# A change to a kernel

A Trainium2 kernel in Tile. Each change is traced through the code before it is run; then its result is given, and at the end why.

## The inputs

From the reference program:

~~~python
D_MODEL = 1024
BATCH = 1
SEQ = 2048
DEPTH = 1
DEC_BATCH = 8
DEC_SEQ = 8
PAST_LEN = 16384
PAGE_SIZE = 128
MIX_W = D_MODEL
CONV_W = MIX_W // 2
RWKV_W = MIX_W - CONV_W
HEAD_DIM = 64
N_HEADS_RWKV = RWKV_W // HEAD_DIM
N_CONV_GROUPS = CONV_W // HEAD_DIM
CONV_K = 3
DECAY_LORA = 64
A_LORA = 64
CONV_COLS = 4 * CONV_W
RWKV_COLS = 4 * RWKV_W + DECAY_LORA + A_LORA
IN_COLS = CONV_COLS + RWKV_COLS
RMS_EPS = 1e-6
GN_EPS = 64e-5
DECAY_SCALE = math.exp(-0.5)
kernel_name = "hybrid_shortconv_rwkv7_decode_step"
_first_inputs = setup_inputs
_narrow_inputs = setup_inputs
_drawn_inputs = setup_inputs
def setup_inputs(seed: int = 0) -> dict:
    key = jax.random.key(seed)
    ks = jax.random.split(key, 24)
    f = jnp.float32
    nrm = lambda i, shape, s: jax.random.normal(ks[i], shape, f) * s
    return {
        "x_prompt": nrm(0, (BATCH, SEQ, D_MODEL), 1.0),
        "x_sample": nrm(1, (DEC_BATCH, DEC_SEQ, D_MODEL), 1.0),
        "state_conv": nrm(2, (DEPTH, DEC_BATCH, CONV_K - 1, CONV_W), 1.0),
        "state_shift": nrm(3, (DEPTH, DEC_BATCH, D_MODEL), 1.0),
        "state_wkv": nrm(4, (DEPTH, DEC_BATCH, N_HEADS_RWKV, HEAD_DIM, HEAD_DIM), 0.5),
        "norm_g": 1.0 + nrm(5, (DEPTH, D_MODEL), 0.02),
        "w_in": nrm(6, (DEPTH, D_MODEL, IN_COLS), D_MODEL ** -0.5),
        "mu_shift": jax.random.uniform(ks[7], (DEPTH, RWKV_COLS), f, 0.0, 1.0),
        "conv_w": nrm(8, (DEPTH, CONV_K, CONV_W), CONV_K ** -0.5),
        "w_dec2": nrm(9, (DEPTH, DECAY_LORA, RWKV_W), 0.1),
        "w0": nrm(10, (DEPTH, RWKV_W), 0.5) + 1.0,
        "w_a2": nrm(11, (DEPTH, A_LORA, RWKV_W), 0.1),
        "a0": nrm(12, (DEPTH, RWKV_W), 0.1),
        "k_k": 0.85 + nrm(13, (DEPTH, RWKV_W), 0.05),
        "k_a": 1.0 + nrm(14, (DEPTH, RWKV_W), 0.05),
        "r_k": nrm(15, (DEPTH, N_HEADS_RWKV, HEAD_DIM), 0.1),
        "lnx_g": 1.0 + nrm(16, (DEPTH, RWKV_W), 0.02),
        "lnx_b": nrm(17, (DEPTH, RWKV_W), 0.02),
        "w_out": nrm(18, (DEPTH, MIX_W, D_MODEL), MIX_W ** -0.5),
        "final_norm_g": 1.0 + nrm(19, (D_MODEL,), 0.02),
    }
def setup_inputs(seed=0):
    import zlib
    import numpy as np
    out = dict(_first_inputs(seed))
    spreads = {}
    factors = {}
    for name, (base, spread) in spreads.items():
        noise = np.random.default_rng([zlib.crc32(name.encode()), seed]).standard_normal(out[name].shape)
        drawn = base * np.exp(spread * noise) if base else spread * noise
        out[name] = __import__('jax').numpy.asarray(drawn.astype(out[name].dtype))
    for name, factor in factors.items():
        out[name] = (out[name] * factor).astype(out[name].dtype)
    return out
def setup_inputs(seed=0):
    out = dict(_narrow_inputs(seed))
    wider = {'k_k': 6.25, 'lnx_g': 10.43, 'lnx_b': 11.02, 'final_norm_g': 3.19}
    for name, times in wider.items():
        mean = out[name].mean()
        out[name] = (mean + times * (out[name] - mean)).astype(out[name].dtype)
    return out
def setup_inputs(seed=0):
    import zlib
    import numpy as np
    out = dict(_drawn_inputs(seed))
    spreads = {}
    factors = {}
    for name, (base, spread) in spreads.items():
        noise = np.random.default_rng([zlib.crc32(name.encode()), seed]).standard_normal(out[name].shape)
        drawn = base * np.exp(spread * noise) if base else spread * noise
        out[name] = __import__('jax').numpy.asarray(drawn.astype(out[name].dtype))
    for name, factor in factors.items():
        out[name] = (out[name] * factor).astype(out[name].dtype)
    return out
~~~

## The kernel

This version passes the check below. Parts that the changes do not touch are left out, as marked.

~~~python
import math
from contextlib import ExitStack
import concourse.bass as bass
import concourse.tile as tile
from concourse import mybir
from concourse._compat import with_exitstack
F32 = mybir.dt.float32
F32R = mybir.dt.float32r
BF16 = mybir.dt.bfloat16
I32 = mybir.dt.int32
AF = mybir.ActivationFunctionType
ALU = mybir.AluOpType
PSUM = bass.MemoryType.PSUM
DRAM = bass.MemoryType.DRAM
D = 1024
CW = 512
HD = 64
KT = D // 128
SEQ = 2048
NB, NS = 8, 8
SAMP = NB * NS
NPAIR = 4
CH = 64
HALF = SEQ // 2
CONV_COLS = 4 * CW
DS = math.exp(-0.5)
RMS_EPS = 1e-6
GN_EPS = 64e-5
MAGIC = float(0x5F3759DF)
TW = 388
C_ID, C_MASK, C_SMASK, C_BONES, C_HSEL, C_SCM, C_SCS, C_BM = 0, 128, 256, 384, 512, 514, 898, 962
NCONST = 970
P_MU, P_KK, P_KA, P_RK, P_LG, P_LB, P_W0, P_A0, P_CW = 0, 17, 21, 25, 29, 33, 37, 41, 45
NPRM = 57
# ... lines 35 to 55 left out
class Blk:
    def __init__(self, i, cols, c0, np_, p0, samp, base):
        self.i, self.cols, self.c0, self.np, self.p0, self.samp = i, cols, c0, np_, p0, samp
        self.o = base + p0
        self.t0 = 0 if samp else self.o
        self.nt = np_ + (SAMP if samp else 0)
        self.ch0 = p0 // CH
        self.nch = np_ // CH
def half_blocks(hf):
    if hf == 0:
        return [Blk(0, 330, 74, 256, 0, True, SAMP), Blk(1, 384, 0, 384, 256, False, SAMP),
                Blk(2, 384, 0, 384, 640, False, SAMP)]
    return [Blk(0, 256, 0, 256, 0, False, 0), Blk(1, 384, 0, 384, 256, False, 0),
            Blk(2, 384, 0, 384, 640, False, 0)]
@with_exitstack
def trunk_kernel(ctx, tc, I, O):
    nc = tc.nc
    act, dve, pe, pool, sync = nc.scalar, nc.vector, nc.tensor, nc.gpsimd, nc.sync
    pools = {}
    for nm in ("const", "xn", "w", "half", "pair", "tmp", "small", "ch"):
        pools[nm] = ctx.enter_context(tc.tile_pool(name=nm, bufs=1))
    psum = ctx.enter_context(tc.tile_pool(name="psum", bufs=1, space=PSUM))
    dram = ctx.enter_context(tc.tile_pool(name="dram", bufs=1, space=DRAM))
    cnt = [0]
    def T(pool, shape, tag, bufs=1, dt=F32):
        cnt[0] += 1
        return pools[pool].tile(shape, dt, tag=tag, bufs=bufs, name=f"{tag}_{cnt[0]}")
    def PS(shape, tag, bufs):
        cnt[0] += 1
        return psum.tile(shape, F32, tag=tag, bufs=bufs, name=f"{tag}_{cnt[0]}")
    def AX(shape):
        return PS(shape, "ax", 2)
    def CX(shape):
        return PS(shape, "cx", 1)
    def tmp():
        return T("tmp", [128, TW], "t", 7)
    def copy(out, in_, scale=1.0, bias=0.0):
        act.activation(out=out, in_=in_, func=AF.Copy, scale=scale, bias=bias)
    def stt(out, in0, scalar, in1, op0=ALU.mult, op1=ALU.mult, eng=dve):
        eng.scalar_tensor_tensor(out=out, in0=in0, scalar=scalar, in1=in1, op0=op0, op1=op1)
    def tt(out, in0, in1, op):
        dve.tensor_tensor(out=out, in0=in0, in1=in1, op=op)
    def mul(out, in0, in1):
        tt(out, in0, in1, ALU.mult)
    def mm(out, lhsT, rhs, start=True, stop=True):
        pe.matmul(out, lhsT=lhsT, rhs=rhs, start=start, stop=stop)
    yd = [[dram.tile([D, bl.nt], F32, name=f"yd{hf}{bl.i}") for bl in half_blocks(hf)] for hf in range(2)]
    cst = T("const", [128, NCONST], "cst")
    sync.dma_start(out=cst, in_=I["consts"])
    ident = cst[:, C_ID:C_ID + 128]
    bones = cst[:, C_BONES:C_BONES + 128]
    hsel = cst[:, C_HSEL:C_HSEL + 2]
    bmask = cst[:, C_BM:C_BM + 8]
    def rowtile():
        return T("half", [128, HALF + SAMP], "la", 1)[:, :D]
    prm = T("const", [128, NPRM], "prm")
    act.dma_start(out=prm, in_=I["params"])
    wda = T("const", [128, CW], "wda")
    act.dma_start(out=wda, in_=I["w_da"])
    stc = T("const", [128, 4, 16], "stc")
    act.dma_start(out=stc, in_=I["state_conv"])
    def pcol(base, i):
        return prm[:, base + i:base + i + 1]
    omm = T("const", [128, 17], "omm")
    dve.tensor_scalar(out=omm, in0=prm[:, P_MU:P_MU + 17], scalar1=-1.0, scalar2=1.0, op0=ALU.mult, op1=ALU.add)
    nkk = T("const", [128, 4], "nkk")
    dve.tensor_scalar(out=nkk, in0=prm[:, P_KK:P_KK + 4], scalar1=-1.0, scalar2=None, op0=ALU.mult)
    hwa = T("const", [128, 8], "hwa")
    dve.tensor_scalar(out=hwa, in0=prm[:, P_W0:P_W0 + 8], scalar1=0.5, scalar2=None, op0=ALU.mult)
    hka = T("const", [128, 4], "hka")
    dve.tensor_scalar(out=hka, in0=prm[:, P_KA:P_KA + 4], scalar1=0.5, scalar2=None, op0=ALU.mult)
    c0 = T("const", [128, 4], "c0")
    dve.tensor_scalar(out=c0, in0=hka, scalar1=-1.0, scalar2=1.0, op0=ALU.mult, op1=ALU.add)
    carry = T("const", [128, 17], "carry")
    ucarry = T("const", [128, 4, 2], "ucarry")
    pool.memset(ucarry, 0.0)
    sst = []
    for p in range(NPAIR):
        t = T("const", [128, 64], f"sst{p}")
        pool.memset(t, 0.0)
        sst.append(t)
    def rsqrt(x, n, rows=128, tag="x"):
        w = 9 if tag == "g" else 1
        nb = 2 if tag == "g" else 4
        y = T("small", [128, w], "nwy" + tag, nb)[:rows, :n]
        a = T("small", [128, w], "nwa" + tag, nb)[:rows, :n]
        dve.tensor_scalar(out=a.bitcast(I32), in0=x.bitcast(I32), scalar1=1, scalar2=None,
                          op0=ALU.logical_shift_right)
        dve.tensor_scalar(out=y.bitcast(I32), in0=a.bitcast(I32), scalar1=-1.0, scalar2=MAGIC,
                          op0=ALU.mult, op1=ALU.add)
        for _ in range(3):
            mul(a, y, y)
            stt(a, a, -0.5, x)
            stt(y, a, 1.5, y, ALU.add, ALU.mult)
        return y
    def norm_rows(src, rows, grow, xt, junk, eng=dve):
        sync.dma_start(out=xt, in_=src)
        ss = T("small", [128, 1], "ss", 4)[:rows]
        act.activation(out=junk, in_=xt.rearrange("p (k c) -> p k c", k=KT), func=AF.Square, accum_out=ss)
        dve.tensor_scalar(out=ss, in0=ss, scalar1=1.0 / D, scalar2=RMS_EPS, op0=ALU.mult, op1=ALU.add)
        r = rsqrt(ss, 1, rows)
        eng.scalar_tensor_tensor(out=xt, in0=xt, scalar=r, in1=grow[:rows], op0=ALU.mult, op1=ALU.mult)
    def split(hi, lo, src, eng=dve):
        copy(hi, src)
        eng.tensor_tensor(out=lo, in0=src, in1=hi.bitcast(F32), op=ALU.subtract)
    def xprep(hf):
        grow = rowtile()
        act.dma_start(out=grow, in_=I["norm_g"].partition_broadcast(128).rearrange("p a d -> p (a d)"))
        xh, xl = [], []
        stage = [0]
        def staging():
            stage[0] += 1
            if stage[0] % 6 == 5:
                return T("half", [128, 1112], "hp3", 1)[:, :D]
            if stage[0] % 6 == 0 and hf == 0:
                return T("pair", [128, 32, 32], "na", 1).rearrange("p a b -> p (a b)")
            return T("half", [128, 1108], "hp", 4)[:, :D]
        for bl in half_blocks(hf):
            h = T("xn", [128, KT, bl.cols], f"xh{bl.i}", 1, F32R)
            l = T("xn", [128, KT, bl.cols], f"xl{bl.i}", 1, F32R)
            xh.append(h)
            xl.append(l)
            if bl.samp:
                pool.memset(h[:, :, 72:74].bitcast(F32), 0.0)
                pool.memset(l[:, :, 72:74].bitcast(F32), 0.0)
                sr = T("small", [128, 144], "sub", 1)[:, :KT * NB].rearrange("p (k b) -> p k b", k=KT)
                act.dma_start(out=sr, in_=I["state_shift"])
                hv = h[:, :, 0:72].rearrange("p k (b j) -> p k b j", j=9)
                lv = l[:, :, 0:72].rearrange("p k (b j) -> p k b j", j=9)
                split(hv[:, :, :, 0], lv[:, :, :, 0], sr)
                xt = staging()[:SAMP]
                norm_rows(I["x_sample"], SAMP, grow, xt, l[:SAMP, :, bl.cols - 128:bl.cols])
                for b in range(NB):
                    act.dma_start(out=O["shift_s"][b:b + 1, :], in_=xt[b * 8 + 7:b * 8 + 8, :])
                ps = AX([128, KT, SAMP])
                for k in range(KT):
                    pe.transpose(out=ps[:, k, :], in_=xt[:, k * 128:(k + 1) * 128], identity=ident[:SAMP, :SAMP])
                split(hv[:, :, :, 1:9], lv[:, :, :, 1:9], ps.rearrange("p k (b j) -> p k b j", j=8))
            for i in range(bl.np // 128):
                tok = hf * HALF + bl.p0 + i * 128
                o = bl.c0 + i * 128
                xt = staging()
                norm_rows(I["x_prompt"][tok:tok + 128, :], 128, grow, xt, l[:, :, o:o + 128])
                if tok + 128 == SEQ:
                    act.dma_start(out=O["shift_p"], in_=xt[127:128, :])
                for q in range(2):
                    ps = AX([128, 4, 128])
                    for k in range(4):
                        kk = q * 4 + k
                        pe.transpose(out=ps[:, k, :], in_=xt[:, kk * 128:(kk + 1) * 128], identity=ident)
                    split(h[:, q * 4:q * 4 + 4, o:o + 128], l[:, q * 4:q * 4 + 4, o:o + 128], ps)
        return xh, xl
    def load_w(src):
        wh = T("w", [128, KT, 128], "wh", 2, F32R)
        wl = T("w", [128, KT, 128], "wl", 2, F32R)
        for q in range(2):
            wr = T("w", [128, 4, 128], "wr", 2)
            sync.dma_start(out=wr, in_=src[:, q * 4:q * 4 + 4, :])
            split(wh[:, q * 4:q * 4 + 4, :], wl[:, q * 4:q * 4 + 4, :], wr, pool)
        return wh, wl
    def project(xs, hf, *tiles):
        ws = [load_w(I["w_in"][col // 128]) for col, _ in tiles]
        for bl in half_blocks(hf):
            for (wh, wl), (_, evac) in zip(ws, tiles):
                xh, xl = xs[0][bl.i], xs[1][bl.i]
                ps = PS([128, bl.cols], "pj", 2)
                for k in range(KT):
                    mm(ps, wh[:, k, :], xh[:, k, :], start=(k == 0), stop=False)
                    mm(ps, wh[:, k, :], xl[:, k, :], start=False, stop=False)
                    mm(ps, wl[:, k, :], xh[:, k, :], start=False, stop=(k == KT - 1))
                evac(bl, ps)
                yield
    def s9(ap):
        return ap[:, 0:72].rearrange("p (b j) -> p b j", j=9)
    def s8(ap):
        return ap[:, 0:64].rearrange("p (b j) -> p b j", j=8)
    def conv_group(xs, hf, g):
# ... lines 233 to 235 left out
        us = u[:, 0:80].rearrange("p (b j) -> p b j", j=10)
        up = u[:, sp:sp + 2 + HALF]
        def ev_h(bl, ps):
            if bl.samp:
                copy(us[:, :, 2:10], s9(ps)[:, :, 1:9])
                copy(us[:, :, 0:2], stc[:, g, :].rearrange("p (b j) -> p b j", j=2))
            if bl.i == 0:
                copy(up[:, 0:2], ucarry[:, g, :])
            copy(up[:, 2 + bl.p0:2 + bl.p0 + bl.np], ps[:, bl.c0:bl.cols])
        def ev_c(bl, ps):
            if bl.samp:
                mul(us[:, :, 2:10], us[:, :, 2:10], s9(ps)[:, :, 1:9])
                for b in range(1):
                    zs = s8(z)
                    copy(zs, us[:, :, 0:8], scale=pcol(P_CW, g))
                    stt(zs, us[:, :, 1:9], pcol(P_CW, 4 + g), zs, ALU.mult, ALU.add)
                    stt(zs, us[:, :, 2:10], pcol(P_CW, 8 + g), zs, ALU.mult, ALU.add)
                cs = T("small", [128, 8, 2], "csv")
                copy(cs, us[:, :, 8:10])
                act.dma_start(out=O["conv_s"][:, g, :], in_=cs.rearrange("p b j -> p (b j)"))
            a, n = bl.p0, bl.np
            cur = up[:, 2 + a:2 + a + n]
            mul(cur, cur, ps[:, bl.c0:bl.cols])
            zp = z[:, bl.o:bl.o + n]
            copy(zp, up[:, a:a + n], scale=pcol(P_CW, g))
            stt(zp, up[:, a + 1:a + 1 + n], pcol(P_CW, 4 + g), zp, ALU.mult, ALU.add)
            stt(zp, cur, pcol(P_CW, 8 + g), zp, ALU.mult, ALU.add)
            if bl.i == 2:
                copy(ucarry[:, g, :], up[:, HALF:HALF + 2])
                if hf == 1:
                    act.dma_start(out=O["conv_p"][:, g, :], in_=ucarry[:, g, :])
        def each(bl, fn):
            if bl.samp:
                fn(s8(z), lambda ps: s9(ps)[:, :, 1:9], lambda t: s8(t))
            fn(z[:, bl.o:bl.o + bl.np], lambda ps: ps[:, bl.c0:bl.cols], lambda t: t[:, 0:bl.np])
        def ev_b(bl, ps):
            each(bl, lambda zz, f, _: mul(zz, zz, f(ps)))
        def ev_g(bl, ps):
            def one(zz, f, ft):
                t = ft(tmp())
                act.activation(out=t, in_=f(ps), func=AF.Tanh, scale=0.5)
                stt(t, t, 1.0, f(ps), ALU.add, ALU.mult)
                mul(zz, zz, t)
            each(bl, one)
            sync.dma_start(out=yd[hf][bl.i][g * 128:(g + 1) * 128, :], in_=z[:, bl.t0:bl.t0 + bl.nt])
        yield from project(xs, hf, (g * 128, ev_h))
        yield from project(xs, hf, (2 * CW + g * 128, ev_c))
        yield from project(xs, hf, (CW + g * 128, ev_b))
        yield from project(xs, hf, (3 * CW + g * 128, ev_g))
    def shifter(hf, i, dst):
        state = {}
        def ev(bl, ps):
            mb = state.pop("mb", None)
            if mb is None:
                mb = tmp()
                if hf == 1:
                    copy(mb[:, 0:1], carry[:, i:i + 1])
            n = bl.cols
            copy(mb[:, 1:1 + n], ps, scale=pcol(P_MU, i))
            if bl.i < 2:
                nx = tmp()
                state["mb"] = nx
                copy(nx[:, 0:1], ps[:, n - 1:n], scale=pcol(P_MU, i))
            elif hf == 0:
                copy(carry[:, i:i + 1], mb[:, n:n + 1])
# ... lines 301 to 310 left out
        def __init__(self, hf, p):
            self.hf, self.p = hf, p
    def heads():
        return ((0, slice(0, 64)), (1, slice(64, 128)))
    def rwkv_pair(S, xs, la):
        hf, p = S.hf, S.p
        S.stored = lambda bl: store_blocks(S, bl)
        samp = hf == 0
# ... lines 319 to 322 left out
        W = T("half", [128, 1112], "hp3", 1)
        S.bls = half_blocks(hf)
        def btiles(tag, per, shape=None):
            return [T("pair", [128, per * mx], f"{tag}{i}", 1) if shape is None else
                    T("pair", [128, mx] + shape, f"{tag}{i}", 1) for i, mx in enumerate((5, 6, 6))]
# ... lines 328 to 339 left out
        def parts(bl):
            r = []
            e = 0
            if bl.samp:
                r.append((0, SAMP, slice(0, 1), Ws, 8))
                e = 1
            r.append((bl.o, bl.np, slice(e, e + bl.nch), Wp[:, bl.ch0:bl.ch0 + bl.nch, :], 64))
            return r
# ... lines 348 to 408 left out
        def amat(bl, ca, n, smask=False):
# ... lines 410 to 442 left out
        def after_v(bl):
            t0, nt = bl.t0, bl.nt
            pb = AX([128, nt])
            mm(pb, bones, rr[:, t0:t0 + nt])
            mul(S.bv[bl.i][:, :nt], pb, S.v[bl.i][:, :nt])
        def after_g(bl, g):
            nt = bl.nt
            t = tmp()
            act.activation(out=t[:, :nt], in_=g[:, :nt], func=AF.Tanh, scale=0.5)
            stt(S.sg[bl.i][:, :nt], t[:, :nt], 1.0, g[:, :nt], ALU.add, ALU.mult)
        def to(tile_, after=None):
            return lambda bl: (tile_[:, bl.t0:bl.t0 + bl.nt], (lambda: after(bl)) if after else None)
        def to_tmp(after):
            def f(bl):
                t = tmp()
                return t, lambda: after(bl, t)
            return f
# ... lines 460 to 466 left out
        for bl in bls:
# ... lines 468 to 475 left out
    def subst(na, x, n, par):
        rows = na.shape[0]
        cw = x.shape[1]
        for s in range(n - 1):
            w = min(s // par + 1, cw)
            m = n - 1 - s
            t = T("small", [128, 144], "sub", 1)[:rows, :w * m].rearrange("p (c t) -> p c t", t=m)
            mul(t, x[:, 0:w, s:s + 1].to_broadcast([rows, w, m]),
                na[:, s, s + 1:n].unsqueeze(1).to_broadcast([rows, w, m]))
            tt(x[:, 0:w, s + 1:n], x[:, 0:w, s + 1:n], t, ALU.add)
            if s % 4 == 3:
                yield
    def store_blocks(S, bl):
        if bl.i == 0:
            cnt[0] += 1
            S.dn = dram.tile([2, 2, 16, 32, 32], F32, tag="dn", bufs=2, name=f"dn_{cnt[0]}")
        e = 1 if bl.samp else 0
        for h in range(2):
            for b in range(2):
                r = h * 64 + b * 32
                sync.dma_start(out=S.dn[h, b, bl.ch0:bl.ch0 + bl.nch].rearrange("c s t -> s c t"),
                               in_=S.AB[bl.i][r:r + 32, e:e + bl.nch, b * 32:b * 32 + 32])
    def inverse(S):
        cb = S.cb
        na = T("pair", [128, 32, 32], "na", 1)
        x = T("pair", [128, 16, 32], "xi", 1)
        pool.memset(x, 0.0)
        xf = x.rearrange("p c t -> p (c t)")
        for q in range(2):
            pool.memset(xf[q * 64:q * 64 + 64, q::34], 1.0)
        for q in range(2):
            sync.dma_start(out=na[q * 64:q * 64 + 64], in_=S.dn.rearrange("h b c s t -> (h b c) s t"))
        if cb:
            ab = S.AB[0][:, 0, 0:64]
            dd = T("small", [128, 8], "dd", 1)
            dve.tensor_reduce(out=dd, in_=ab.rearrange("p (b t) -> p t b", t=8), axis=mybir.AxisListType.X, op=ALU.add)
            nas = T("small", [16, 8, 8], "nas", 1)
            sync.dma_start(out=nas, in_=dd)
            xs_ = T("small", [16, 8, 8], "xis", 1)
            pool.memset(xs_, 0.0)
            pool.memset(xs_.rearrange("p c t -> p (c t)")[:, 0::9], 1.0)
            yield from subst(nas, xs_, 8, 1)
            d2 = T("small", [128, 8], "d2", 1)
            sync.dma_start(out=d2, in_=xs_)
            mul(ab.rearrange("p (b t) -> p b t", t=8), d2.unsqueeze(1).to_broadcast([128, 8, 8]),
                bmask.unsqueeze(2).to_broadcast([128, 8, 8]))
        yield from subst(na, x, 32, 2)
        yield
        cnt[0] += 1
        dx = dram.tile([2, 2, 16, 16, 2, 32], F32, tag="dx", bufs=2, name=f"dx_{cnt[0]}")
        for q in range(2):
            sync.dma_start(out=dx[:, :, :, :, q, :].rearrange("h b c s t -> (h b c) s t"), in_=x[q * 64:q * 64 + 64])
        ty = T("pair", [128, 2, 16, 32], "na", 1)
        t1, ys = ty[:, 0], ty[:, 1]
        for bl in S.bls:
            AB, n, c0_ = S.AB[bl.i], bl.nch, bl.ch0
            e = 1 if bl.samp else 0
            for h in range(2):
                for b in range(2):
                    r = h * 64 + b * 32
                    sync.dma_start(out=AB[r:r + 32, e:e + n, b * 32:b * 32 + 32],
                                   in_=dx[h, b, c0_:c0_ + n].rearrange("c s q t -> (s q) c t"))
            dve.transpose(out=t1[:, c0_:c0_ + n, :], in_=AB[:, e:e + n, 0:32])
            py = CX([128, n, 32])
            for c in range(n):
# ... lines 541 to 543 left out
            copy(ys[32:64, c0_:c0_ + n], py[32:64])
            dve.tensor_copy(out=ys[96:128, c0_:c0_ + n], in_=py[96:128])
            pt = CX([128, n, 32])
            for c in range(n):
# ... lines 548 to 550 left out
            copy(AB[0:32, e:e + n, 32:64], pt[0:32])
            dve.tensor_copy(out=AB[64:96, e:e + n, 32:64], in_=pt[64:96])
    def group_tiles(S, bi, ca, n):
        bt = T("ch", [128, 4, 128], "bt", 2)
        sv = T("ch", [128, 4, 2, 64], "sv", 2)
        pb = CX([128, 4, 128])
        for i in range(n):
            pe.transpose(out=pb[:, i, :], in_=S.bk[bi][:, ca + i].rearrange("p a t -> p (a t)"), identity=ident)
        copy(bt[:, 0:n, :], pb[:, 0:n, :])
        o = ca * 64
        if n == 1:
            pv = CX([64, 128])
            pe.transpose(out=pv, in_=S.v[bi][:, o:o + 64], identity=ident)
            copy(sv[64:128, 0, 0, :], pv[:, 0:64])
            copy(sv[0:64, 0, 1, :], pv[:, 64:128])
        else:
            m = n // 2
            pv = CX([128, m, 128])
            for i in range(m):
                pe.transpose(out=pv[:, i, :], in_=S.v[bi][:, o + i * 128:o + i * 128 + 128], identity=ident)
            svv = sv.rearrange("p (i r) h v -> p i r h v", r=2)
            for par in range(2):
                rows = slice(par * 64, par * 64 + 64)
                copy(svv[64:128, 0:m, par, 0, :], pv[rows, :, 0:64])
                copy(svv[0:64, 0:m, par, 1, :], pv[rows, :, 64:128])
        return bt, sv
    def chain_banks():
        return PS([128, 4, 64], "ca", 1), PS([128, 2, 64], "cb", 1)
    def wkv(S):
        hf, p, cb = S.hf, S.p, S.cb
        def chunk(bi, c, q, wc, bt, sv, i, po, nxt, pc, sample=None):
            L, AB = [S.L[h][bi] for h in range(2)], S.AB[bi]
            px, pu, pm = pc[0][:, 2 * (i % 2)], pc[0][:, 2 * (i % 2) + 1], pc[1][:, i % 2]
            for h, hs in heads():
                mm(px[hs], L[h][:, c, 0:64], sv[:, i, h, :])
            for h, hs in heads():
                mm(po[hs], L[h][:, c, 64:128], sv[:, i, h, :], start=True, stop=False)
            xs_ = T("ch", [128, 64], "xs", 2)
            if sample is None:
                for h, hs in heads():
                    vs = slice(64, 128) if h == 0 else slice(0, 64)
                    mm(pm[hs], bt[vs, i, hs], sv[vs, i, h, :], start=True, stop=False)
                dve.tensor_copy(out=xs_, in_=px)
                tS = T("ch", [128, 64], "tS", 2)
                for h, hs in heads():
                    copy(tS[hs], sv[hs, i, h, :], scale=S.wc[hs, wc:wc + 1])
            else:
                tt(xs_, px, sample, ALU.add)
            for h, hs in heads():
                mm(pu[hs], AB[hs, c, 0:64], xs_[hs])
            if sample is None:
                u = T("ch", [128, 64], "u", 2)
                dve.tensor_scalar(out=u, in0=pu, scalar1=S.Q[:, q:q + 1], scalar2=None, op0=ALU.mult)
                for h, hs in heads():
                    mm(pm[hs], bt[hs, i, hs], u[hs], start=False, stop=True)
                for h, hs in heads():
                    stt(nxt(h)[hs], pm[hs], S.wc[hs, wc:wc + 1], tS[hs], ALU.mult, ALU.add)
                us = (u, u)
            else:
                us = (sv[:, i, 0, :], sv[:, i, 1, :])
                for h, hs in heads():
                    dve.tensor_scalar(out=us[h][hs], in0=pu[hs], scalar1=S.Q[hs, q:q + 1], scalar2=None,
                                      op0=ALU.mult)
            for h, hs in heads():
                mm(po[hs], AB[hs, c, 64:128], us[h][hs], start=False, stop=True)
        groups = []
        for bl in S.bls:
            e = 1 if bl.samp else 0
            for g in range(0, bl.nch, 4):
                groups.append((bl, e + g, min(4, bl.nch - g)))
        ob = T("ch", [128, 6, 64], "c2", 4)
        if cb:
            sample_chunk(S, chunk, ob)
        bt, sv = group_tiles(S, 0, groups[0][1], groups[0][2])
        for h, hs in heads():
            pool.tensor_copy(out=sv[hs, 0, h, :], in_=sst[p][hs])
        po = None
        for gi, (bl, ca, n) in enumerate(groups):
            e = 1 if bl.samp else 0
            if ca == e:
                po = PS([128, bl.nch, 64], "oo", 1)
                if bl.i:
                    ob = T("ch", [128, 6, 64], "c2", 4)
            nbt, nsv = bt, sv
            pc = chain_banks()
# ... lines 636 to 646 left out
                chunk(bl.i, ca + i, cb + bl.ch0 + c, bl.ch0 + c, bt, sv, i, po[:, c], nxt, pc)
            bt, sv = nbt, nsv
            if ca - e + n == bl.nch:
                copy(ob[:, e:e + bl.nch, :], po)
                gn_out(S, ob, bl)
        if hf == 1:
            sync.dma_start(out=O["wkv_p"][p], in_=sst[p])
    def sample_chunk(S, chunk, ob):
        p = S.p
        s0 = T("ch", [128, 9, 64], "c2", 4)[:, :8]
        act.dma_start(out=s0, in_=I["state_wkv"][p])
        bt, sv = group_tiles(S, 0, 0, 1)
        pool.memset(sv[0:64, 0, 0, :], 0.0)
        pool.memset(sv[64:128, 0, 1, :], 0.0)
        pp_ = CX([128, 8, 2, 8])
        for b in range(8):
            for h, hs in heads():
                mm(pp_[hs, b], s0[hs, b, :], S.L[h][0][hs, 0, :].rearrange("p (a t) -> p a t", a=2)[:, :, b * 8:b * 8 + 8])
        pts = T("ch", [128, 9, 64], "c2", 4)[:, :2]
        for a in range(2):
            copy(pts[:, a, :].rearrange("p (b j) -> p b j", j=8), pp_[:, :, a, :])
        pt = CX([128, 128])
        pe.transpose(out=pt, in_=pts.rearrange("p a t -> p (a t)"), identity=ident)
        xo = T("ch", [128, 2, 64], "xo", 1)
        for a in range(2):
            for h, hs in heads():
                copy(xo[hs, a, :], pt[a * 64:a * 64 + 64, hs])
        po = PS([128, 1, 64], "oo", 1)
        chunk(0, 0, 0, None, bt, sv, 0, po[:, 0], None, chain_banks(), sample=xo[:, 0, :])
        tt(ob[:, 0, :], po[:, 0], xo[:, 1, :], ALU.add)
        zm = T("ch", [128, 9, 64], "c2", 4)[:, :8]
        pm = CX([128, 8, 64])
        for h, hs in heads():
            mul(zm, sv[:, 0, h, :].unsqueeze(1).to_broadcast([128, 8, 64]),
                bmask.unsqueeze(2).to_broadcast([128, 8, 64]))
            mm(pm[hs], bt[:, 0, hs], zm)
            if h == 0:
                zm = T("ch", [128, 9, 64], "c2", 4)[:, :8]
        tt(s0, pm, s0, ALU.add)
        mul(s0, s0, S.wcs.unsqueeze(2).to_broadcast([128, 8, 64]))
        sync.dma_start(out=O["wkv_s"][p], in_=s0)
    def gn_out(S, ob, bl):
        e = 1 if bl.samp else 0
        n = bl.nch + e
        BV, SG = S.bv[bl.i], S.sg[bl.i]
        p = S.p
        st = T("small", [128, 9, 6], "st", 1)[:, :n]
        for i in range(n):
            dve.bn_stats(out=st[:, i, :], in_=ob[:, i, :])
        a = T("small", [128, 9], "ga", 1)[:, :n]
        m = T("small", [128, 9], "gm", 1)[:, :n]
        v = T("small", [128, 9], "gv", 1)[:, :n]
        tt(a, st[:, :, 1], st[:, :, 4], ALU.subtract)
        mul(a, a, a)
        tt(m, st[:, :, 1], st[:, :, 4], ALU.add)
        tt(v, st[:, :, 2], st[:, :, 5], ALU.add)
        stt(v, a, 16.0, v, ALU.mult, ALU.add)
        dve.tensor_scalar(out=v, in0=v, scalar1=1.0 / 64, scalar2=GN_EPS, op0=ALU.mult, op1=ALU.add)
        r = rsqrt(v, n, 128, "g")
        stt(m, m, -0.5, r)
        for i in range(n):
            act.activation(out=ob[:, i, :], in_=ob[:, i, :], func=AF.Identity, scale=r[:, i:i + 1],
                           bias=m[:, i:i + 1])
        yo = T("ch", [128, 9 * 64], "c2", 4)[:, :n * 64]
        m2 = bl.nch // 2
        pt = CX([128, m2, 128])
        for i in range(m2):
            pe.transpose(out=pt[:, i, :], in_=ob[:, e + 2 * i:e + 2 * i + 2, :].rearrange("p c v -> p (c v)"),
                         identity=ident)
        yv = yo[:, e * 64:].rearrange("p (i r t) -> p i r t", r=2, t=64)
        bvv = BV[:, e * 64:n * 64].rearrange("p (i r t) -> p i r t", r=2, t=64)
        for h, hs in heads():
            for par in range(2):
                stt(yv[hs, :, par, :], pt[par * 64:par * 64 + 64, :, hs], pcol(P_LG, p)[hs], bvv[hs, :, par, :],
                    ALU.mult, ALU.add)
        if e:
            pt = CX([64, 128])
            pe.transpose(out=pt, in_=ob[:, 0, :], identity=ident)
            for h, hs in heads():
                stt(yo[hs, 0:64], pt[:, hs], pcol(P_LG, p)[hs], BV[hs, 0:64], ALU.mult, ALU.add)
        stt(yo, yo, pcol(P_LB, p), SG[:, :n * 64], ALU.add, ALU.mult)
        sync.dma_start(out=yd[S.hf][bl.i][CW + p * 128:CW + (p + 1) * 128, :], in_=yo)
    def out_weights():
        woh, wol = [], []
        for i, (a, n) in enumerate(((0, 2), (2, 3), (5, 3))):
            h = T("xn", [128, n, D], f"xh{i}", 1, F32R)
            l = T("xn", [128, n, D], f"xl{i}", 1, F32R)
            for k in range(n):
                kk = a + k
                wr = T("half", [128, 1108], "hp", 4)[:, :D]
                sync.dma_start(out=wr, in_=I["w_out"][kk * 128:(kk + 1) * 128, :])
                split(h[:, k, :], l[:, k, :], wr, pool if k % 2 else dve)
                woh.append(h[:, k, :])
                wol.append(l[:, k, :])
        return woh, wol
    def out_tile(woh, wol, frow, ysrc, rows, xsrc, dst):
        yr = T("half", [128, 1112], "hp3", 1)[:, :D].rearrange("p (k t) -> p k t", k=KT)[:, :, :rows]
        sync.dma_start(out=yr, in_=ysrc.rearrange("(k p) t -> p k t", p=128))
        yh = T("w", [128, KT, 128], "wh", 2, F32R)[:, :, :rows]
        yl = T("w", [128, KT, 128], "wl", 2, F32R)[:, :, :rows]
        copy(yh, yr, scale=0.5)
        stt(yl, yr, 0.5, yh.bitcast(F32), ALU.mult, ALU.subtract)
        xt = T("half", [128, 1108], "hp", 4)[:, :D][:rows]
        sync.dma_start(out=xt, in_=xsrc)
        ss = T("small", [128, 2], "ss2", 2)[:rows]
        junk = T("w", [128, D], "wr", 2, BF16)[:rows]
        for q in range(2):
            ps = PS([128, 512], "pj", 2)[:rows]
            cs = slice(q * 512, (q + 1) * 512)
            for k in range(KT):
                mm(ps, yh[:, k, :], woh[k][:, cs], start=(k == 0), stop=False)
                mm(ps, yh[:, k, :], wol[k][:, cs], start=False, stop=False)
                mm(ps, yl[:, k, :], woh[k][:, cs], start=False, stop=(k == KT - 1))
            tt(xt[:, cs], ps, xt[:, cs], ALU.add)
            act.activation(out=junk[:, cs], in_=xt[:, cs], func=AF.Square, accum_out=ss[:, q:q + 1])
        s = T("small", [128, 1], "ss", 4)[:rows]
        tt(s, ss[:, 0:1], ss[:, 1:2], ALU.add)
        dve.tensor_scalar(out=s, in0=s, scalar1=1.0 / D, scalar2=RMS_EPS, op0=ALU.mult, op1=ALU.add)
        r = rsqrt(s, 1, rows)
        stt(xt, xt, r, frow[:rows])
        act.dma_start(out=dst, in_=xt)
    def run(gen):
        for _ in gen:
            pass
    xs = xprep(0)
    for s in range(8):
        hf, p = divmod(s, NPAIR)
        if p == 0:
            la = T("half", [128, HALF + SAMP], "la", 1)
            def after_la(bl):
                act.activation(out=la[0:64, bl.t0:bl.t0 + bl.nt], in_=la[0:64, bl.t0:bl.t0 + bl.nt], func=AF.Tanh)
            run(project(xs, hf, (CONV_COLS + 3 * CW,
                                 shifter(hf, 12, lambda bl: (la[:, bl.t0:bl.t0 + bl.nt], lambda: after_la(bl))))))
        S = Pair(hf, p)
        run(rwkv_pair(S, xs, la))
# ... lines 782 to 786 left out
        if s != 3:
            run(conv_group(xs, hf, p))
    woh, wol = out_weights()
    frow = rowtile()
    sync.dma_start(out=frow, in_=I["final_norm_g"].partition_broadcast(128))
    for hf in range(2):
        for bl in half_blocks(hf):
            e = SAMP if bl.samp else 0
            for i in range(bl.np // 128):
                t = slice(hf * HALF + bl.p0 + i * 128, hf * HALF + bl.p0 + (i + 1) * 128)
                out_tile(woh, wol, frow, yd[hf][bl.i][:, e + i * 128:e + (i + 1) * 128], 128, I["x_prompt"][t, :], O["y_p"][t, :])
            if bl.samp:
                out_tile(woh, wol, frow, yd[hf][bl.i][:, 0:SAMP], SAMP, I["x_sample"], O["y_s"])
_OUTS = [("y_p", (SEQ, D)), ("y_s", (SAMP, D)), ("conv_p", (128, 4, 2)), ("shift_p", (1, D)),
         ("wkv_p", (NPAIR, 128, HD)), ("conv_s", (128, 4, 16)), ("shift_s", (NB, D)),
         ("wkv_s", (NPAIR, 128, NB, HD))]
def layout(inputs):
    import numpy as np
    def cols(name):
        return np.asarray(inputs[name]).reshape(-1, 128).T
    a = {n: np.asarray(inputs[n]) for n in inputs}
    r = {
        "consts": constants(),
        "params": np.concatenate([cols(n) for n in ("mu_shift", "k_k", "k_a", "r_k", "lnx_g", "lnx_b", "w0", "a0",
                                                    "conv_w")], axis=1),
        "w_da": np.concatenate([a["w_dec2"][0], a["w_a2"][0]], axis=0),
        "state_conv": a["state_conv"].reshape(NB * 2, 4, 128).transpose(2, 1, 0),
        "state_shift": a["state_shift"].reshape(NB, KT, 128).transpose(2, 1, 0),
        "state_wkv": a["state_wkv"].reshape(NB, NPAIR, 2, HD, HD).transpose(1, 2, 4, 0, 3).reshape(
            NPAIR, 128, NB, HD),
        "w_in": a["w_in"].reshape(KT, 128, -1, 128).transpose(2, 1, 0, 3),
        "w_out": a["w_out"][0],
        "norm_g": a["norm_g"],
        "final_norm_g": a["final_norm_g"],
        "x_prompt": a["x_prompt"][0],
        "x_sample": a["x_sample"].reshape(SAMP, D),
    }
    return {n: np.ascontiguousarray(v) for n, v in r.items()}
def kernel(**inputs):
    import concourse.bacc as bacc
    from concourse.bass_utils import run_bass_kernel_spmd
    nc = bacc.Bacc("TRN2", target_bir_lowering=False, num_devices=1)
    arrays, I, O = {}, {}, {}
    for name, a in layout(inputs).items():
        arrays[f"in_{name}"] = a
        I[name] = nc.dram_tensor(f"in_{name}", a.shape, mybir.dt.from_np(a.dtype), kind="ExternalInput").ap()
    for name, shape in _OUTS:
        O[name] = nc.dram_tensor(f"out_{name}", shape, F32, kind="ExternalOutput").ap()
# ... lines 835 to 844 left out
~~~

## The check

Each version is built for the chip and then run in the instruction-level simulator with its race detector on. The run must end, and the outputs must be finite and agree with the reference within bounds. A version can fail by a data race, a semaphore race, a deadlock, NaN or inf, wrong values, a read of memory that it has not written, or a refusal by the build. The simulator fills memory that was never written with NaN and refuses most reads of bytes that still belong to an earlier tile. Tile gives a tile its slot at its first write; tiles of one tag take their slots in the order in which the code first writes them, while other ready work may be reordered; a deadlock over slots is found when the kernel is built.

## Change 1, to the kernel above

~~~diff
--- before.py
+++ after.py
@@ -101,7 +101,9 @@
         pe.matmul(out, lhsT=lhsT, rhs=rhs, start=start, stop=stop)
     yd = [[dram.tile([D, bl.nt], F32, name=f"yd{hf}{bl.i}") for bl in half_blocks(hf)] for hf in range(2)]
     cst = T("const", [128, NCONST], "cst")
-    sync.dma_start(out=cst, in_=I["consts"])
+    warm = T("small", [128, 1], "ss", 2)
+    pool.memset(warm, 0.0)
+    act.activation(out=warm, in_=warm, func=AF.Square)
     ident = cst[:, C_ID:C_ID + 128]
     bones = cst[:, C_BONES:C_BONES + 128]
     hsel = cst[:, C_HSEL:C_HSEL + 2]
@@ -109,34 +111,37 @@
     def rowtile():
         return T("half", [128, HALF + SAMP], "la", 1)[:, :D]
     prm = T("const", [128, NPRM], "prm")
-    act.dma_start(out=prm, in_=I["params"])
     wda = T("const", [128, CW], "wda")
-    act.dma_start(out=wda, in_=I["w_da"])
     stc = T("const", [128, 4, 16], "stc")
-    act.dma_start(out=stc, in_=I["state_conv"])
+    def load_params():
+        act.dma_start(out=cst[:, 128:], in_=I["consts"][:, 128:])
+        act.dma_start(out=prm, in_=I["params"])
+        act.dma_start(out=wda, in_=I["w_da"])
+        act.dma_start(out=stc, in_=I["state_conv"])
     def pcol(base, i):
         return prm[:, base + i:base + i + 1]
     omm = T("const", [128, 17], "omm")
-    dve.tensor_scalar(out=omm, in0=prm[:, P_MU:P_MU + 17], scalar1=-1.0, scalar2=1.0, op0=ALU.mult, op1=ALU.add)
     nkk = T("const", [128, 4], "nkk")
-    dve.tensor_scalar(out=nkk, in0=prm[:, P_KK:P_KK + 4], scalar1=-1.0, scalar2=None, op0=ALU.mult)
     hwa = T("const", [128, 8], "hwa")
-    dve.tensor_scalar(out=hwa, in0=prm[:, P_W0:P_W0 + 8], scalar1=0.5, scalar2=None, op0=ALU.mult)
     hka = T("const", [128, 4], "hka")
-    dve.tensor_scalar(out=hka, in0=prm[:, P_KA:P_KA + 4], scalar1=0.5, scalar2=None, op0=ALU.mult)
     c0 = T("const", [128, 4], "c0")
-    dve.tensor_scalar(out=c0, in0=hka, scalar1=-1.0, scalar2=1.0, op0=ALU.mult, op1=ALU.add)
     carry = T("const", [128, 17], "carry")
     ucarry = T("const", [128, 4, 2], "ucarry")
     pool.memset(ucarry, 0.0)
+    def derive():
+        dve.tensor_scalar(out=omm, in0=prm[:, P_MU:P_MU + 17], scalar1=-1.0, scalar2=1.0, op0=ALU.mult, op1=ALU.add)
+        dve.tensor_scalar(out=nkk, in0=prm[:, P_KK:P_KK + 4], scalar1=-1.0, scalar2=None, op0=ALU.mult)
+        dve.tensor_scalar(out=hwa, in0=prm[:, P_W0:P_W0 + 8], scalar1=0.5, scalar2=None, op0=ALU.mult)
+        dve.tensor_scalar(out=hka, in0=prm[:, P_KA:P_KA + 4], scalar1=0.5, scalar2=None, op0=ALU.mult)
+        dve.tensor_scalar(out=c0, in0=hka, scalar1=-1.0, scalar2=1.0, op0=ALU.mult, op1=ALU.add)
     sst = []
     for p in range(NPAIR):
         t = T("const", [128, 64], f"sst{p}")
         pool.memset(t, 0.0)
         sst.append(t)
     def rsqrt(x, n, rows=128, tag="x"):
-        w = 9 if tag == "g" else 1
-        nb = 2 if tag == "g" else 4
+        w = {"g": 6, "n": 3, "x": 1}[tag]
+        nb = 2
         y = T("small", [128, w], "nwy" + tag, nb)[:rows, :n]
         a = T("small", [128, w], "nwa" + tag, nb)[:rows, :n]
         dve.tensor_scalar(out=a.bitcast(I32), in0=x.bitcast(I32), scalar1=1, scalar2=None,
@@ -148,19 +153,14 @@
             stt(a, a, -0.5, x)
             stt(y, a, 1.5, y, ALU.add, ALU.mult)
         return y
-    def norm_rows(src, rows, grow, xt, junk, eng=dve):
-        sync.dma_start(out=xt, in_=src)
-        ss = T("small", [128, 1], "ss", 4)[:rows]
-        act.activation(out=junk, in_=xt.rearrange("p (k c) -> p k c", k=KT), func=AF.Square, accum_out=ss)
-        dve.tensor_scalar(out=ss, in0=ss, scalar1=1.0 / D, scalar2=RMS_EPS, op0=ALU.mult, op1=ALU.add)
-        r = rsqrt(ss, 1, rows)
-        eng.scalar_tensor_tensor(out=xt, in0=xt, scalar=r, in1=grow[:rows], op0=ALU.mult, op1=ALU.mult)
     def split(hi, lo, src, eng=dve):
         copy(hi, src)
         eng.tensor_tensor(out=lo, in0=src, in1=hi.bitcast(F32), op=ALU.subtract)
     def xprep(hf):
         grow = rowtile()
         act.dma_start(out=grow, in_=I["norm_g"].partition_broadcast(128).rearrange("p a d -> p (a d)"))
+        if hf == 0:
+            act.dma_start(out=cst[:, 0:128], in_=I["consts"][:, 0:128])
         xh, xl = [], []
         stage = [0]
         def staging():
@@ -175,35 +175,52 @@
             l = T("xn", [128, KT, bl.cols], f"xl{bl.i}", 1, F32R)
             xh.append(h)
             xl.append(l)
+            rows = []
+            if bl.samp:
+                rows.append((I["x_sample"], SAMP, bl.c0 + 128))
+            for i in range(bl.np // 128):
+                tok = hf * HALF + bl.p0 + i * 128
+                rows.append((I["x_prompt"][tok:tok + 128, :], 128, bl.c0 + i * 128))
+            ss = T("small", [128, 3], "ssx", 2)[:, :len(rows)]
+            if bl.samp:
+                pool.memset(ss, 1.0)
+            xts = []
+            for j, (src, n, o) in enumerate(rows):
+                xt = staging()[:n]
+                sync.dma_start(out=xt, in_=src)
+                act.activation(out=l[:n, :, o:o + 128], in_=xt.rearrange("p (k c) -> p k c", k=KT), func=AF.Square,
+                               accum_out=ss[:n, j:j + 1])
+                xts.append(xt)
+            if bl.samp:
+                sr = T("small", [128, 144], "sub", 1)[:, :KT * NB].rearrange("p (k b) -> p k b", k=KT)
+                act.dma_start(out=sr, in_=I["state_shift"])
+                load_params()
+            dve.tensor_scalar(out=ss, in0=ss, scalar1=1.0 / D, scalar2=RMS_EPS, op0=ALU.mult, op1=ALU.add)
+            r = rsqrt(ss, len(rows), 128, "n")
+            for j, xt in enumerate(xts):
+                stt(xt, xt, r[:rows[j][1], j:j + 1], grow[:rows[j][1]])
             if bl.samp:
                 pool.memset(h[:, :, 72:74].bitcast(F32), 0.0)
                 pool.memset(l[:, :, 72:74].bitcast(F32), 0.0)
-                sr = T("small", [128, 144], "sub", 1)[:, :KT * NB].rearrange("p (k b) -> p k b", k=KT)
-                act.dma_start(out=sr, in_=I["state_shift"])
                 hv = h[:, :, 0:72].rearrange("p k (b j) -> p k b j", j=9)
                 lv = l[:, :, 0:72].rearrange("p k (b j) -> p k b j", j=9)
                 split(hv[:, :, :, 0], lv[:, :, :, 0], sr)
-                xt = staging()[:SAMP]
-                norm_rows(I["x_sample"], SAMP, grow, xt, l[:SAMP, :, bl.cols - 128:bl.cols])
-                for b in range(NB):
-                    act.dma_start(out=O["shift_s"][b:b + 1, :], in_=xt[b * 8 + 7:b * 8 + 8, :])
+                xt = xts.pop(0)
+                rows.pop(0)
+                pool.dma_start(out=O["shift_s"], in_=xt[7:SAMP:8, :])
                 ps = AX([128, KT, SAMP])
                 for k in range(KT):
                     pe.transpose(out=ps[:, k, :], in_=xt[:, k * 128:(k + 1) * 128], identity=ident[:SAMP, :SAMP])
                 split(hv[:, :, :, 1:9], lv[:, :, :, 1:9], ps.rearrange("p k (b j) -> p k b j", j=8))
-            for i in range(bl.np // 128):
-                tok = hf * HALF + bl.p0 + i * 128
-                o = bl.c0 + i * 128
-                xt = staging()
-                norm_rows(I["x_prompt"][tok:tok + 128, :], 128, grow, xt, l[:, :, o:o + 128])
-                if tok + 128 == SEQ:
-                    act.dma_start(out=O["shift_p"], in_=xt[127:128, :])
+            for xt, (_, _, o) in zip(xts, rows):
                 for q in range(2):
                     ps = AX([128, 4, 128])
                     for k in range(4):
                         kk = q * 4 + k
                         pe.transpose(out=ps[:, k, :], in_=xt[:, kk * 128:(kk + 1) * 128], identity=ident)
                     split(h[:, q * 4:q * 4 + 4, o:o + 128], l[:, q * 4:q * 4 + 4, o:o + 128], ps)
+            if hf == 1 and bl.i == 2:
+                act.dma_start(out=O["shift_p"], in_=xts[-1][127:128, :])
         return xh, xl
     def load_w(src):
         wh = T("w", [128, KT, 128], "wh", 2, F32R)
@@ -258,8 +275,10 @@
             mul(cur, cur, ps[:, bl.c0:bl.cols])
             zp = z[:, bl.o:bl.o + n]
             copy(zp, up[:, a:a + n], scale=pcol(P_CW, g))
-            stt(zp, up[:, a + 1:a + 1 + n], pcol(P_CW, 4 + g), zp, ALU.mult, ALU.add)
-            stt(zp, cur, pcol(P_CW, 8 + g), zp, ALU.mult, ALU.add)
+            for j in (1, 2):
+                t = tmp()[:, 0:n]
+                copy(t, up[:, a + j:a + j + n], scale=pcol(P_CW, 4 * j + g))
+                pool.tensor_tensor(out=zp, in0=zp, in1=t, op=ALU.add)
             if bl.i == 2:
                 copy(ucarry[:, g, :], up[:, HALF:HALF + 2])
                 if hf == 1:
@@ -515,7 +534,7 @@
             pool.memset(xs_, 0.0)
             pool.memset(xs_.rearrange("p c t -> p (c t)")[:, 0::9], 1.0)
             yield from subst(nas, xs_, 8, 1)
-            d2 = T("small", [128, 8], "d2", 1)
+            d2 = T("small", [128, 8], "dd", 1)
             sync.dma_start(out=d2, in_=xs_)
             mul(ab.rearrange("p (b t) -> p b t", t=8), d2.unsqueeze(1).to_broadcast([128, 8, 8]),
                 bmask.unsqueeze(2).to_broadcast([128, 8, 8]))
@@ -653,7 +672,7 @@
             sync.dma_start(out=O["wkv_p"][p], in_=sst[p])
     def sample_chunk(S, chunk, ob):
         p = S.p
-        s0 = T("ch", [128, 9, 64], "c2", 4)[:, :8]
+        s0 = T("ch", [128, 8, 64], "c2", 4)[:, :8]
         act.dma_start(out=s0, in_=I["state_wkv"][p])
         bt, sv = group_tiles(S, 0, 0, 1)
         pool.memset(sv[0:64, 0, 0, :], 0.0)
@@ -662,7 +681,7 @@
         for b in range(8):
             for h, hs in heads():
                 mm(pp_[hs, b], s0[hs, b, :], S.L[h][0][hs, 0, :].rearrange("p (a t) -> p a t", a=2)[:, :, b * 8:b * 8 + 8])
-        pts = T("ch", [128, 9, 64], "c2", 4)[:, :2]
+        pts = T("ch", [128, 8, 64], "c2", 4)[:, :2]
         for a in range(2):
             copy(pts[:, a, :].rearrange("p (b j) -> p b j", j=8), pp_[:, :, a, :])
         pt = CX([128, 128])
@@ -674,14 +693,14 @@
         po = PS([128, 1, 64], "oo", 1)
         chunk(0, 0, 0, None, bt, sv, 0, po[:, 0], None, chain_banks(), sample=xo[:, 0, :])
         tt(ob[:, 0, :], po[:, 0], xo[:, 1, :], ALU.add)
-        zm = T("ch", [128, 9, 64], "c2", 4)[:, :8]
+        zm = T("ch", [128, 8, 64], "c2", 4)[:, :8]
         pm = CX([128, 8, 64])
         for h, hs in heads():
             mul(zm, sv[:, 0, h, :].unsqueeze(1).to_broadcast([128, 8, 64]),
                 bmask.unsqueeze(2).to_broadcast([128, 8, 64]))
             mm(pm[hs], bt[:, 0, hs], zm)
             if h == 0:
-                zm = T("ch", [128, 9, 64], "c2", 4)[:, :8]
+                zm = T("ch", [128, 8, 64], "c2", 4)[:, :8]
         tt(s0, pm, s0, ALU.add)
         mul(s0, s0, S.wcs.unsqueeze(2).to_broadcast([128, 8, 64]))
         sync.dma_start(out=O["wkv_s"][p], in_=s0)
@@ -707,7 +726,7 @@
         for i in range(n):
             act.activation(out=ob[:, i, :], in_=ob[:, i, :], func=AF.Identity, scale=r[:, i:i + 1],
                            bias=m[:, i:i + 1])
-        yo = T("ch", [128, 9 * 64], "c2", 4)[:, :n * 64]
+        yo = T("ch", [128, 8 * 64], "c2", 4)[:, :n * 64]
         m2 = bl.nch // 2
         pt = CX([128, m2, 128])
         for i in range(m2):
@@ -759,7 +778,7 @@
                 mm(ps, yl[:, k, :], woh[k][:, cs], start=False, stop=(k == KT - 1))
             tt(xt[:, cs], ps, xt[:, cs], ALU.add)
             act.activation(out=junk[:, cs], in_=xt[:, cs], func=AF.Square, accum_out=ss[:, q:q + 1])
-        s = T("small", [128, 1], "ss", 4)[:rows]
+        s = T("small", [128, 1], "ss", 2)[:rows]
         tt(s, ss[:, 0:1], ss[:, 1:2], ALU.add)
         dve.tensor_scalar(out=s, in0=s, scalar1=1.0 / D, scalar2=RMS_EPS, op0=ALU.mult, op1=ALU.add)
         r = rsqrt(s, 1, rows)
@@ -769,6 +788,7 @@
         for _ in gen:
             pass
     xs = xprep(0)
+    derive()
     for s in range(8):
         hf, p = divmod(s, NPAIR)
         if p == 0:
@@ -795,8 +815,7 @@
             for i in range(bl.np // 128):
                 t = slice(hf * HALF + bl.p0 + i * 128, hf * HALF + bl.p0 + (i + 1) * 128)
                 out_tile(woh, wol, frow, yd[hf][bl.i][:, e + i * 128:e + (i + 1) * 128], 128, I["x_prompt"][t, :], O["y_p"][t, :])
-            if bl.samp:
-                out_tile(woh, wol, frow, yd[hf][bl.i][:, 0:SAMP], SAMP, I["x_sample"], O["y_s"])
+    out_tile(woh, wol, frow, yd[0][0][:, 0:SAMP], SAMP, I["x_sample"], O["y_s"])
 _OUTS = [("y_p", (SEQ, D)), ("y_s", (SAMP, D)), ("conv_p", (128, 4, 2)), ("shift_p", (1, D)),
          ("wkv_p", (NPAIR, 128, HD)), ("conv_s", (128, 4, 16)), ("shift_s", (NB, D)),
          ("wkv_s", (NPAIR, 128, NB, HD))]
~~~

### Trace

1. Hunks in order.
- `cst` load removed; new `warm` tile, tag "ss", bufs 2, memset on GpSimd, Square on ScalarE.
- `prm`, `wda`, `stc` and `cst[:, 128:]` loads move into `load_params()`.
- `omm`, `nkk`, `hwa`, `hka`, `c0` move into `derive()`.
- `rsqrt`: widths g 6, n 3, x 1; bufs 2.
- `norm_rows` removed.
- `xprep`: `cst[:, 0:128]` loaded at hf 0; per-block batched norm, tag "ssx", junk into `l`; `shift_s` becomes one GpSimd DMA from `xt[7:SAMP:8, :]`; `shift_p` moves.
- `ev_c`: two taps through `tmp()` (tag "t", 7 slots) and a GpSimd add.
- `d2` takes tag "dd", bufs 1.
- Tag "c2" shrinks from 9×64 to 8×64.
- `out_tile`: "ss" bufs 2.
- `derive()` called after `xprep(0)`; sample `out_tile` moved last.

2. Are the constants written before their first read? `ident` is `cst[:, 0:128]`, loaded at the top of `xprep(0)` ahead of the first `pe.transpose`. `load_params()` runs in block 0 of hf 0, which is the sample block, and covers columns 128 to 969. `bones`, `hsel`, `bmask`, `prm`, `stc` and `wda` have no reader in `xprep`. `derive()` reads `prm` after that and precedes the `for s in range(8)` loop. Every printed read follows its write.

3. `warm`. `pool.memset(warm, 0.0)` writes it, and the in-place Square reads and rewrites it. Both "ss" allocations now say 2, and the one in `norm_rows` is gone. The tile is released after the Square.

4. Narrowed widths. In `gn_out`, `n = bl.nch + e`: hf 0 gives 4+1=5, 6, 6; hf 1 gives 4, 6, 6. The maximum 6 fits width 6, and `yo` needs 384 of 512 columns. Tag "n": `len(rows)` is 3, 3, 3 and then 2, 3, 3. Each `rsqrt` call takes one `y` and one `a`, both consumed before the next call. `s0`, `zm` use 8 and `pts` uses 2 of 8.

5. Batched norm, block 0 of hf 0. Rows: sample (n 64, o 202), prompt (o 74), prompt (o 202). The sample junk lands at `l[:64, :, 202:330]`, the same as the old `bl.cols - 128`. The sample column has `accum_out` on partitions 0 to 63 only. `pool.memset(ss, 1.0)` fills partitions 64 to 127, so the 128-row `tensor_scalar` and `rsqrt` read written bytes. Does `accum_out` add onto the 1.0? The Trainium skill, "VectorE: DVE Perf Modes", treats an accumulator output as a read of the accumulator into its destination for that engine. For ScalarE, the accumulator sums inside the engine. Blocks 1 and 2 have no memset and are fully written by the accumulations. All junk writes to `l` precede the `split` writes of the same columns in program order, so the real values land last.

6. Staging slots. hf 0 counter: block 0 takes 1, 2, 3 ("hp" ×3); block 1 takes 4 ("hp"), 5 ("hp3"), 6 ("na"); block 2 takes 7, 8, 9 ("hp" ×3). Stage 7 needs a freed slot, and stages 1 to 3 are released by block 0's transposes and, for stage 1, also the `shift_s` DMA, which wait on nothing later. hf 1: block 0 takes 1, 2; block 1 takes 3, 4 ("hp") and 5 ("hp3"); block 2 takes 6, 7, 8 ("hp"). At most three staging tiles must be live at once against four slots. The call of `xprep(1)` is left out (lines 782 to 786), as is what holds "hp" and "hp3" at that moment. The sequence of tags per stage is unchanged, but up to three are now held together instead of one.

7. `shift_p`. At hf 1, block 2, `xts[-1]` holds tokens 1024+640+256=1920 to 2047; row 127 is the last token, already scaled by `stt(xt, xt, r…)`. This matches the old value.

8. `shift_s`. `xt[7:SAMP:8, :]` names partitions 7, 15, …, 63 with a step of 8 partitions in dim 0: 8 rows of 1024 against `O["shift_s"]` of shape (8, 1024). Is the step legal? The Trainium skill, "SBUF — State Buffer", demands a dim 0 step of exactly one row for compute engines. For DMA, the page "DMA: Bandwidth & Descriptors" warns about non-leading dims that step partitions and states that the partition comes from dim 0. Here the step sits in dim 0 and the only later dim is contiguous within the row, so that warning does not apply. Whether a dim 0 step above one is accepted for a DMA, the Trainium skill does not say. There is no cast and no transpose. If honoured, the rows are the old `b * 8 + 7`. The read follows the normalising `stt`. This remains an open risk.

9. Taps in `ev_c`. j=1 gives `up[:, a+1:a+1+n]` with column `4 + g`; j=2 gives `up[:, a+2:a+2+n]`, which is `cur`, with column `8 + g`. n ≤ 384 fits TW 388. `zp` and `t` are SBUF fp32 and start at partition 0, legal for GpSimd. The two GpSimd adds work partition by partition, so each core rereads only its own rows. The sum differs from the fused form by rounding only. Each `t` is released after its add. The printed `run(conv_group(...))` runs alone; any interleaved use for s = 3 lies in left-out lines, as does the definition of `z`.

10. `d2` on tag "dd", one slot. `dd` is written by `tensor_reduce` and last read by `sync.dma_start(out=nas, in_=dd)`. `d2` is first written by the DMA from `xs_`, after `subst(nas, xs_, 8, 1)`, which itself depends on `nas`. The slot is therefore free by then. The next pair's `dd` waits on the `mul` that reads `d2`, which is earlier in the program. No cycle forms.

11. `sr` on tag "sub", one slot: loaded earlier, read by the first `split`; the next "sub" tile appears only in `subst`.

12. Sample `out_tile` last. `yd[0][0][:, 0:64]` is a DRAM tile of its own name, written in hf 0 and never recycled. With "ss" and "nwyx" at 2, each call takes one tile of each and releases it within the call.

13. Space. "c2" drops 4×256 B; "ssx", "nwyn", "nwan" add a few padded slots. The net is a reduction.

14. Weighing. No printed line yields a certain fault. The riskiest new access is the strided-partition read `xt[7:SAMP:8, :]`, where the step lies in dim 0 and the rows equal the old ones; a refusal by the build is the likeliest failure. Second comes slot pressure on "hp" in `xprep(1)`, bounded at three of four. The partial column of `ss` is closed by `pool.memset(ss, 1.0)`. The forecast is a pass.

Verdict before the run: it passes the check (chance of passing: 70 in 100).

### Result

The version passed the check.

## Why change 1 passed

A near version read memory that it had not written, or went out of bounds:

~~~text
RuntimeError: Attempt to read data for sbuf tensor ssx_1233_7299 (id: 896) accessed memory that's potentially conflicting with
  - ssx_34_198 (line 82, id: 34)
~~~

From that version to this one:

~~~diff
--- before.py
+++ after.py
@@ -182,5 +182,5 @@
                 tok = hf * HALF + bl.p0 + i * 128
                 rows.append((I["x_prompt"][tok:tok + 128, :], 128, bl.c0 + i * 128))
-            ss = T("small", [128, 3], "ssx", 2)
+            ss = T("small", [128, 3], "ssx", 2)[:, :len(rows)]
             if bl.samp:
                 pool.memset(ss, 1.0)
@@ -193,7 +193,9 @@
                 xts.append(xt)
             if bl.samp:
+                sr = T("small", [128, 144], "sub", 1)[:, :KT * NB].rearrange("p (k b) -> p k b", k=KT)
+                act.dma_start(out=sr, in_=I["state_shift"])
                 load_params()
             dve.tensor_scalar(out=ss, in0=ss, scalar1=1.0 / D, scalar2=RMS_EPS, op0=ALU.mult, op1=ALU.add)
-            r = rsqrt(ss[:, :len(rows)], len(rows), 128, "n")
+            r = rsqrt(ss, len(rows), 128, "n")
             for j, xt in enumerate(xts):
                 stt(xt, xt, r[:rows[j][1], j:j + 1], grow[:rows[j][1]])
@@ -201,6 +203,4 @@
                 pool.memset(h[:, :, 72:74].bitcast(F32), 0.0)
                 pool.memset(l[:, :, 72:74].bitcast(F32), 0.0)
-                sr = T("small", [128, 144], "sub", 1)[:, :KT * NB].rearrange("p (k b) -> p k b", k=KT)
-                act.dma_start(out=sr, in_=I["state_shift"])
                 hv = h[:, :, 0:72].rearrange("p k (b j) -> p k b j", j=9)
                 lv = l[:, :, 0:72].rearrange("p k (b j) -> p k b j", j=9)
~~~

The tightest place is the batched sum of squares on tag "ssx", three columns wide with two slots. `len(rows)` is 3, 3, 3 for hf 0 and 2, 3, 3 for hf 1. Block 0 of hf 1 has 256 tokens and no sample rows, so `pool.memset(ss, 1.0)` is skipped and `accum_out=ss[:n, j:j + 1]` writes columns 0 and 1 only. The slice `T("small", [128, 3], "ssx", 2)[:, :len(rows)]` keeps `dve.tensor_scalar(out=ss, in0=ss, ...)` on those two columns.

The near version sliced only at `rsqrt(ss[:, :len(rows)], ...)`. The same `tensor_scalar` line therefore read column 2, which that tile never wrote. The rule comes from the check and the message: most reads of bytes that still belong to an earlier tile are refused.

Counting `cnt` through the near version makes `ssx_34` the tile of block 1 of hf 0. With two slots taken in turn, the fourth "ssx" tile lands on the second's slot. `ssx_1233` is thus likely block 0 of hf 1, and the reader likely that `tensor_scalar`; the message names no instruction.

In the near version `rsqrt` ignored the stale column, so harm on a chip looks unlikely (not run). The simulator pass settles nothing about the chip.

The trace in hindsight. The forecast was right. Its reasons skipped the place that broke the near version. Step 4 counted "2, 3, 3" for hf 1, but step 5 closed only the sample block (by the memset) and blocks 1 and 2. It never tested block 0 of hf 1 or named `[:, :len(rows)]`, and step 14 ranked other risks. Steps 2, 5, 6 and 10 carried the pass. The result settles, for build and simulator only, that `xt[7:SAMP:8, :]` is accepted (step 8) and that "hp" does not deadlock in `xprep(1)` (step 6). Steps 6 and 9 rested partly on left-out lines.

To carry over. When per-row statistics are batched into one fixed-width tile and the row count differs between blocks, list for each block the columns written and compare them with every instruction that reads the tile. Start with the shortest block and with any block that a conditional memset skips.
